# A change to a kernel

A Trainium2 kernel in Tile. Each change is traced through the code before it is run; then its result is given, and at the end why.

## The inputs

From the reference program:

~~~python
D_MODEL = 1024
BATCH = 1
SEQ = 512
DEPTH = 2
N_MIXERS = 2
N_A_LAYERS = (DEPTH + N_MIXERS - 1) // N_MIXERS
N_B_LAYERS = DEPTH // N_MIXERS
A_HEADS = D_MODEL // 128
A_DHEAD = D_MODEL // (2 * A_HEADS)
A_VDIM = 2 * A_DHEAD
Q_BLOCK = 128
R_HEADS = max(4, D_MODEL // 256)
R_DK = D_MODEL // R_HEADS
R_DV = 2 * R_DK
CHUNK = 128
D_FF = 4 * D_MODEL
PLE_DIM = 256
EPS = 1e-6
kernel_name = "hybrid_diffattn_retnet_sqrelu_ple"
_drawn_inputs = setup_inputs
def setup_inputs(seed: int = 0) -> dict:
    key = jax.random.key(seed)
    ks = jax.random.split(key, 24)
    f32 = jnp.float32
    def nrm(k, shape, scale):
        return jax.random.normal(k, shape, f32) * scale
    def gain(k, shape):
        return 1.0 + 0.02 * jax.random.normal(k, shape, f32)
    return {
        "x": nrm(ks[0], (BATCH, SEQ, D_MODEL), 1.0),
        "p": nrm(ks[1], (DEPTH, BATCH, SEQ, PLE_DIM), 1.0),
        "norm_mix": gain(ks[2], (DEPTH, D_MODEL)),
        "norm_mlp": gain(ks[3], (DEPTH, D_MODEL)),
        "norm_pe": gain(ks[4], (DEPTH, D_MODEL)),
        "a_w_qkv": nrm(ks[5], (N_A_LAYERS, D_MODEL, 3 * D_MODEL), D_MODEL ** -0.5),
        "a_w_o": nrm(ks[6], (N_A_LAYERS, A_HEADS * A_VDIM, D_MODEL), (A_HEADS * A_VDIM) ** -0.5),
        "a_g_q": gain(ks[7], (N_A_LAYERS, A_DHEAD)),
        "a_g_k": gain(ks[8], (N_A_LAYERS, A_DHEAD)),
        "a_lam_q1": nrm(ks[9], (N_A_LAYERS, A_DHEAD), 0.1),
        "a_lam_k1": nrm(ks[10], (N_A_LAYERS, A_DHEAD), 0.1),
        "a_lam_q2": nrm(ks[11], (N_A_LAYERS, A_DHEAD), 0.1),
        "a_lam_k2": nrm(ks[12], (N_A_LAYERS, A_DHEAD), 0.1),
        "a_g_sub": gain(ks[13], (N_A_LAYERS, A_VDIM)),
        "r_w_in": nrm(ks[14], (N_B_LAYERS, D_MODEL, 2 * R_HEADS * R_DK + 2 * R_HEADS * R_DV), D_MODEL ** -0.5),
        "r_w_out": nrm(ks[15], (N_B_LAYERS, R_HEADS * R_DV, D_MODEL), (R_HEADS * R_DV) ** -0.5),
        "r_g_gn": gain(ks[16], (N_B_LAYERS, R_DV)),
        "mlp_w1": nrm(ks[17], (DEPTH, D_MODEL, D_FF), D_MODEL ** -0.5),
        "mlp_w2": nrm(ks[18], (DEPTH, D_FF, D_MODEL), 0.5 * D_FF ** -0.5),
        "pe_w_up": nrm(ks[19], (DEPTH, PLE_DIM, D_MODEL), PLE_DIM ** -0.5),
        "pe_w_gate": nrm(ks[20], (DEPTH, D_MODEL, D_MODEL), D_MODEL ** -0.5),
    }
def setup_inputs(seed=0):
    import zlib
    import numpy as np
    out = dict(_drawn_inputs(seed))
    spreads = {}
    factors = {'norm_mlp': 4.381,
     'norm_pe': 64.0,
     'a_g_q': 3.969,
     'a_g_k': 4.388,
     'a_lam_q1': 4.81,
     'a_lam_k1': 8.0,
     'a_g_sub': 3.858,
     'r_g_gn': 58.29,
     'a_lam_q2': 8.0,
     'a_lam_k2': 8.0}
    for name, (base, spread) in spreads.items():
        noise = np.random.default_rng([zlib.crc32(name.encode()), seed]).standard_normal(out[name].shape)
        drawn = base * np.exp(spread * noise) if base else spread * noise
        out[name] = __import__('jax').numpy.asarray(drawn.astype(out[name].dtype))
    for name, factor in factors.items():
        out[name] = (out[name] * factor).astype(out[name].dtype)
    return out
~~~

## The kernel

This version passes the check below.

~~~python
import math
from contextlib import ExitStack
import numpy as np
import concourse.bass as bass
import concourse.tile as tile
from concourse import mybir
from concourse._compat import with_exitstack
F32 = mybir.dt.float32
F32R = mybir.dt.float32r
AF = mybir.ActivationFunctionType
ALU = mybir.AluOpType
AX = mybir.AxisListType
P = 128
T = 512
NT = T // P
D = 1024
KD = D // P
FF = 4096
PLE = 256
AH = 8
DH = 64
RH = 4
RDK = 256
RDV = 512
EPS = 1e-6
LAM_INIT = 0.8 - 0.6 * math.exp(-0.3 * 0)
MASK = 1e38
C_MIX, C_MLP, C_PE = 0, 16, 32
C_GQ, C_GK, C_GSUB, C_GGN, C_LAM = 48, 49, 50, 51, 55
N_SMALL = C_LAM + 256
class Weights:
    def __init__(self, tc, pool, order, ahead):
        self.tc, self.nc, self.pool, self.order, self.ahead = tc, tc.nc, pool, order, ahead
        self.made = []
        self.at = 0
        self.lo_engines = (self.nc.vector,)
        self.parts = 1
    def load(self):
        nc = self.nc
        i = len(self.made)
        src = self.order[i]
        raw = self.pool.tile([P, 1024], F32, name=f"raw{i}", tag="raw", bufs=RAW_BUFS)
        hi = self.pool.tile([P, 1024], F32R, name=f"wh{i}", tag="wh", bufs=W_BUFS)
        lo = self.pool.tile([P, 1024], F32R, name=f"wl{i}", tag="wl", bufs=W_BUFS)
        n = 1024 // self.parts
        for c in range(self.parts):
            s = slice(c * n, c * n + n)
            self.tc.keep_in_program_order(nc.sync.dma_start(out=raw[:, s], in_=src[:, s]))
            nc.scalar.copy(out=hi[:, s], in_=raw[:, s])
            m = n // len(self.lo_engines)
            for j, e in enumerate(self.lo_engines):
                r = slice(c * n + j * m, c * n + j * m + m)
                e.tensor_tensor(out=lo[:, r], in0=raw[:, r], in1=hi[:, r].bitcast(F32), op=ALU.subtract)
        self.made.append((hi, lo))
    def next(self):
        i = self.at
        self.at += 1
        while len(self.made) < min(i + 1 + self.ahead, len(self.order)):
            self.load()
        pair = self.made[i]
        self.made[i] = None
        return pair
RAW_BUFS = 2
W_BUFS = 5
SLOTS = 32
@with_exitstack
def decoder_trunk(ctx: ExitStack, tc, xT, pT, small, dist, decay, ident,
                  w_v, w_qk, w_o, w_up0, w1_0, w2_0, w_g0,
                  w_rv, w_rqk, w_rg, w_ro, w_up1, w1_1, w2_1, w_g1, out):
    nc = tc.nc
    gp = ctx.enter_context(tc.tile_pool(name="gp", bufs=1))
    pp = ctx.enter_context(tc.tile_pool(name="pp", bufs=1, space=bass.MemoryType.PSUM))
    def psum(tag, bufs, name):
        return pp.tile([P, T], F32, name=name, tag=tag, bufs=bufs)
    def ps_mm(name):
        return psum("mm", 3, name)
    def ps_s(name):
        return psum("s", 2, name)
    def ps_tr(name):
        return psum("tr", 2, name)
    def ps_av(name):
        return psum("av", 1, name)
    def load(out, in_):
        tc.keep_in_program_order(nc.sync.dma_start(out=out, in_=in_))
    def slot(name, dt=F32):
        return gp.tile([P, T], dt, name=name, tag="slot", bufs=SLOTS)
    def gate_order(up, g):
        return [up[0], up[1]] + [g[i] for i in range(8)]
    order = []
    order += [w_v[i] for i in range(4)]
    order += [w_qk[i] for i in range(8)]
    order += [w_v[i] for i in range(4, 8)]
    order += [w_qk[i] for i in range(8, 16)]
    order += [w_o[i] for i in range(8)]
    for c in range(4):
        order += [w1_0[8 * c + i] for i in range(8)]
        order += [w2_0[8 * c + i] for i in range(8)]
    order += gate_order(w_up0, w_g0)
    for h in range(RH):
        order += [w_rv[4 * h + i] for i in range(4)]
        order += [w_rqk[4 * h + i] for i in range(4)]
        order += [w_rg[4 * h + i] for i in range(4)]
        order += [w_ro[4 * h + i] for i in range(4)]
    for c in range(4):
        order += [w1_1[8 * c + i] for i in range(8)]
        order += [w2_1[8 * c + i] for i in range(8)]
    order += gate_order(w_up1, w_g1)
    W = Weights(tc, gp, order, W_BUFS - 1)
    def split_into(hi, lo, src, scale=None, lo_engine=None):
        e = lo_engine or nc.vector
        if scale is None:
            nc.scalar.copy(out=hi, in_=src)
            e.tensor_tensor(out=lo, in0=src, in1=hi.bitcast(F32), op=ALU.subtract)
        else:
            nc.scalar.activation(out=hi, in_=src, func=AF.Copy, scale=scale)
            nc.vector.scalar_tensor_tensor(
                out=lo, in0=src, scalar=scale, in1=hi.bitcast(F32), op0=ALU.mult, op1=ALU.subtract
            )
    def hilo(pool, name, src, shape=(P, T), tag=None, bufs=None, scale=None):
        tag = tag or name
        hi = pool.tile(list(shape), F32R, name=name + "h", tag=tag + "h", bufs=bufs)
        lo = pool.tile(list(shape), F32R, name=name + "l", tag=tag + "l", bufs=bufs)
        split_into(hi, lo, src, scale)
        return hi, lo
    def slots(name, src, scale=None, lo_engine=None):
        hi = slot(name + "h", F32R)
        lo = slot(name + "l", F32R)
        split_into(hi, lo, src, scale, lo_engine)
        return hi, lo
    def mm3(ps, a, b, start, stop):
        nc.tensor.matmul(ps, a[0], b[0], start=start, stop=False)
        nc.tensor.matmul(ps, a[0], b[1], start=False, stop=False)
        nc.tensor.matmul(ps, a[1], b[0], start=False, stop=stop)
    def cols(pair, *ix):
        return tuple(t[(slice(None), *ix)] for t in pair)
    def block(pair, k):
        return tuple(t.rearrange("p (a n) -> p a n", a=2)[:, k % 2, :] for t in pair)
    def token(pair, tt):
        return cols(pair, slice(tt * P, tt * P + P))
    def tiles(n, begin, unit, end, late=None):
        i = 0
        if late is not None:
            st = [begin(0), begin(1)]
            for j in range(2):
                for k in range(KD - 1):
                    unit(st[j], j, k)
                if j == 0:
                    late[0]()
            for j in range(2):
                unit(st[j], j, KD - 1)
            late[1]()
            for j in range(2):
                end(st[j], j)
            i = 2
        for j in range(i, n):
            s = begin(j)
            for k in range(KD):
                unit(s, j, k)
            end(s, j)
    def make_z(src, gain_col, k, make=slot):
        zh = make(f"zh{gain_col}_{k}", F32R)
        zl = make(f"zl{gain_col}_{k}", F32R)
        split_into(zh, zl, src, sm[:, gain_col + k : gain_col + k + 1])
        return zh, zl
    def squares(acc, src, k):
        if k == 0:
            nc.scalar.activation(out=acc, in_=src, func=AF.Square)
        else:
            sq = slot("sq")
            nc.scalar.activation(out=sq, in_=src, func=AF.Square)
            nc.gpsimd.tensor_tensor(out=acc, in0=acc, in1=sq, op=ALU.add)
    def inverse_rms(rs, ps, n):
        nc.scalar.activation(out=rs, in_=ps, func=AF.Sqrt, bias=eps, scale=1.0 / n)
        nc.vector.reciprocal(out=rs, in_=rs)
    def column_sums(ps, pair):
        nc.tensor.matmul(ps, ones_r, pair[0], start=True, stop=False)
        nc.tensor.matmul(ps, ones_r, pair[1], start=False, stop=True)
    def rs_rows(acc, name):
        rs = slot(name)
        st = {}
        def first():
            st["ps"] = ps_av(name + "p")
            column_sums(st["ps"], slots(name + "s", acc))
        def second():
            inverse_rms(rs, st["ps"], D)
        return (first, second), rs
    def rst_columns(acc, rst, name):
        ps = ps_tr(name)
        for tt in range(NT):
            nc.tensor.matmul(ps[:, tt : tt + 1], acc[:, tt * P : tt * P + P], ones[:, 0:1], start=True, stop=True)
        nc.vector.tensor_scalar(
            out=rst, in0=ps[:, 0:NT], scalar1=1.0 / D, scalar2=EPS, op0=ALU.mult, op1=ALU.add
        )
        nc.gpsimd.tensor_tensor(out=rst, in0=rst, in1=mhalf[:, 0:NT], op=ALU.pow)
    sm = gp.tile([P, N_SMALL], F32, name="sm")
    load(sm, small)
    eps = gp.tile([P, 1], F32, name="eps")
    nc.vector.memset(eps, EPS)
    ones = gp.tile([P, P], F32, name="ones")
    nc.vector.memset(ones, 1.0)
    ones_r = gp.tile([P, P], F32R, name="ones_r")
    nc.scalar.copy(out=ones_r, in_=ones)
    mhalf = gp.tile([P, 8], F32, name="mhalf")
    nc.vector.memset(mhalf, -0.5)
    acc = slot("acc_a")
    z = []
    W.parts = 2
    for k in range(KD):
        t = slot(f"xin{k}")
        load(t, xT[k])
        z.append(make_z(t, C_MIX, k))
        squares(acc, t, k)
        if k % 2 == 0:
            W.load()
            W.parts = 1
    with tc.tile_pool(name="at", bufs=1) as ap:
        rst = ap.tile([P, NT], F32, name="rst")
        v = {}
        def put_v(ps, b, tt):
            for j in range(2):
                v[2 * b + j, tt] = hilo(
                    ap, f"v{b}{tt}{j}", ps[:, j * 256 : j * 256 + 256], shape=(P, 256), tag="v", bufs=10,
                    scale=rst[:, tt : tt + 1],
                )
        pv = [ps_mm(f"pv{tt}") if tt < 3 else ps_av(f"pv{tt}") for tt in range(NT)]
        for k in range(KD):
            if k % 2 == 0:
                w = W.next()
            for tt in range(NT):
                mm3(pv[tt], token(z[k], tt), block(w, k), k == 0, k == KD - 1)
        rst_columns(acc, rst, "prst0")
        W.lo_engines = (nc.gpsimd, nc.vector)
        idn = ap.tile([P, P], F32, name="idn")
        load(idn, ident)
        dst = ap.tile([P, T], F32, name="dst")
        load(dst, dist)
        tc.keep_in_program_order(nc.scalar.preload_act_table_set("natural_log_exp_and_others"))
        lp = ap.tile([P, 2, DH], F32, name="lp")
        lamv = sm[:, C_LAM : C_LAM + 256].rearrange("p (a b d) -> p a b d", a=2, b=2)
        nc.vector.tensor_tensor(out=lp, in0=lamv[:, :, 0, :], in1=lamv[:, :, 1, :], op=ALU.mult)
        ls = ap.tile([P, 2], F32, name="ls")
        nc.vector.tensor_reduce(out=ls, in_=lp, axis=AX.X, op=ALU.add)
        nc.scalar.activation(out=ls, in_=ls, func=AF.Exp)
        nlam = ap.tile([P, 1], F32, name="nlam")
        nc.vector.tensor_tensor(out=nlam, in0=ls[:, 1:2], in1=ls[:, 0:1], op=ALU.subtract)
        nc.vector.tensor_scalar(out=nlam, in0=nlam, scalar1=-LAM_INIT, scalar2=None, op0=ALU.add)
        gq = ap.tile([P, 1], F32, name="gq")
        nc.vector.tensor_scalar(out=gq, in0=sm[:, C_GQ : C_GQ + 1], scalar1=-(DH ** -0.5), scalar2=None, op0=ALU.mult)
        gk = sm[:, C_GK : C_GK + 1]
        gs = ap.tile([P, 1], F32, name="gs")
        nc.vector.tensor_scalar(out=gs, in0=sm[:, C_GSUB : C_GSUB + 1], scalar1=1.0 - LAM_INIT, scalar2=None, op0=ALU.mult)
        for tt in range(NT):
            put_v(pv[tt], 0, tt)
        qkt, res, eT, po, oT = {}, {}, {}, {}, {}
        aT, bias, mn, su = {}, {}, {}, {}
        def norm_qk(ps, g, tt):
            sq = slot("qks")
            nc.scalar.activation(out=sq, in_=ps, func=AF.Square, scale=rst[:, tt : tt + 1])
            t = slot("qkt")
            nc.scalar.activation(out=t, in_=ps, func=AF.Copy, scale=rst[:, tt : tt + 1])
            r = ap.tile([P, 8], F32, name="qkr", tag="qkr", bufs=3)
            nc.vector.tensor_reduce(out=r, in_=sq.rearrange("p (a d) -> p a d", a=8), axis=AX.X, op=ALU.add)
            nc.vector.tensor_scalar(out=r, in0=r, scalar1=1.0 / DH, scalar2=EPS, op0=ALU.mult, op1=ALU.add)
            y = ap.tile([P, 8], F32, name="qky", tag="qky", bufs=3)
            nc.scalar.activation(out=y, in_=r, func=AF.Ln)
            nc.scalar.activation(out=y, in_=y, func=AF.Exp, scale=-0.5)
            u = ap.tile([P, 8], F32, name="qku", tag="qku", bufs=3)
            nc.vector.tensor_tensor(out=u, in0=y, in1=y, op=ALU.mult)
            nc.vector.tensor_tensor(out=u, in0=u, in1=r, op=ALU.mult)
            nc.vector.tensor_scalar(out=u, in0=u, scalar1=-0.5, scalar2=1.5, op0=ALU.mult, op1=ALU.add)
            nc.vector.tensor_tensor(out=r, in0=y, in1=u, op=ALU.mult)
            qkt[g, tt] = t, r
        def scale_qk(g, tt):
            t, r = qkt[g, tt]
            a = t.rearrange("p (a d) -> p a d", a=8)
            (
                nc.vector.tensor_tensor(
                    out=a, in0=a, in1=r.rearrange("p (a o) -> p a o", o=1).broadcast_to([P, 8, DH]), op=ALU.mult
                )
            )
        def turn_qk(g, tt):
            if tt == 0:
                for what in "qk":
                    for part in "hl":
                        res[g, what, part] = ap.tile(
                            [P, 2, T], F32R, name=f"{what}{part}{g}", tag=f"{what}{part}", bufs=2
                        )
            tf = qkt.pop((g, tt))[0]
            pt = ps_tr(f"ptqk{g}{tt}")
            for j in range(4):
                nc.tensor.transpose(pt[:, j * P : j * P + P], tf[:, j * P : j * P + P], idn)
            for n, (what, gain) in enumerate((("q", gq), ("k", gk))):
                split_into(
                    res[g, what, "h"][:, :, tt * P : tt * P + P],
                    res[g, what, "l"][:, :, tt * P : tt * P + P],
                    pt[:, 2 * n * P : 2 * n * P + 2 * P].rearrange("p (a n) -> p a n", a=2),
                    gain,
                )
        def scores(h, i):
            g, j = h // 2, h % 2
            q = (res[g, "q", "h"][:, j, :], res[g, "q", "l"][:, j, :])
            k = (res[g, "k", "h"][:, j, :], res[g, "k", "l"][:, j, :])
            if i == 0:
                bias[h] = ap.tile([P, T], F32, name="bias", tag="bias", bufs=2)
                nc.gpsimd.tensor_scalar(
                    out=bias[h], in0=dst, scalar1=2.0 ** (-8.0 * (h + 1) / AH), scalar2=0.0, op0=ALU.mult, op1=ALU.add
                )
                mn[h] = ap.tile([P, NT, 2], F32, name="mn", tag="mn", bufs=3)
                su[h] = ap.tile([P, NT, 2], F32, name="su", tag="su", bufs=3)
            n = P * (i + 1)
            es = (ap.tile([P, n], F32, name=f"e{i}", tag=f"e{i}", bufs=4), slot("es")[:, 0:n])
            pss = [ps_s(f"ps{h}{i}{c}") for c in range(2)]
            for m in range(3):
                for c in range(2):
                    rows = slice(DH * c, DH * c + DH)
                    a = q[1 if m == 2 else 0][rows, i * P : i * P + P]
                    b = k[1 if m == 1 else 0][rows, 0:n]
                    nc.tensor.matmul(pss[c][:, 0:n], a, b, start=m == 0, stop=m == 2)
            for c in range(2):
                nc.vector.tensor_tensor_reduce(
                    out=es[c], in0=pss[c][:, 0:n], in1=bias[h][:, T - n : T], op0=ALU.add, op1=ALU.min,
                    scale=1.0, scalar=3e38, accum_out=mn[h][:, i, c : c + 1],
                )
                nc.scalar.activation(
                    out=es[c], in_=es[c], func=AF.Exp, scale=-1.0, bias=mn[h][:, i, c : c + 1],
                    accum_out=su[h][:, i, c : c + 1],
                )
            nc.vector.reciprocal(out=su[h][:, i, :], in_=su[h][:, i, :])
            nc.vector.tensor_scalar(
                out=es[1], in0=es[1], scalar1=su[h][:, i, 1:2], scalar2=nlam, op0=ALU.mult, op1=ALU.mult
            )
            nc.vector.scalar_tensor_tensor(
                out=es[0], in0=es[0], scalar=su[h][:, i, 0:1], in1=es[1], op0=ALU.mult, op1=ALU.add
            )
            eT[h, i] = es[0]
        def turn_a(h, kt):
            n = T - kt * P
            pt = ps_tr(f"pt{h}{kt}")
            for i in range(kt, NT):
                nc.tensor.transpose(pt[:, (i - kt) * P : (i - kt + 1) * P], eT[h, i][:, kt * P : kt * P + P], idn)
            aT[h, kt] = hilo(ap, f"aT{kt}", pt[:, 0:n], shape=(P, n), bufs=1 if kt < 2 else 2)
        def values(h, kt):
            if kt == 0:
                po[h] = ps_s(f"po{h}") if h == AH - 1 else ps_av(f"po{h}")
            j = h % 2
            mm3(
                po[h][:, kt * P : T], cols(v[h // 2, kt], slice(j * P, j * P + P)), aT.pop((h, kt)),
                kt == 0, kt == NT - 1,
            )
            if kt == NT - 1:
                sq = slot("osq")
                nc.scalar.activation(out=sq, in_=po[h], func=AF.Square)
                po[h] = po[h], sq, slots(f"osq{h}", sq, lo_engine=getattr(nc, E_OSQ))
        def sub_norm(h):
            ps, sq, pair = po.pop(h)
            pn = ps_tr(f"pn{h}")
            column_sums(pn, pair)
            nc.scalar.activation(out=sq, in_=pn, func=AF.Ln, bias=eps, scale=1.0 / P)
            nc.scalar.activation(out=sq, in_=sq, func=AF.Exp, scale=-0.5)
            nc.vector.scalar_tensor_tensor(out=sq, in0=ps, scalar=gs, in1=sq, op0=ALU.mult, op1=ALU.mult)
            oT[h] = slots(f"oT{h}", sq)
        plan = []
        def place(pos, fn, *args):
            plan.append((pos, len(plan), fn, args))
        cur = {}
        def token_unit(what, b, tt, k):
            if tt == 0 and k == 0:
                cur["blk"] = [W.next() for _ in range(4)]
            if k == 0:
                cur[tt] = (ps_s if (what, b) == ("qk", 0) and tt < 2 else ps_mm)(f"p{what}{b}{tt}")
            mm3(cur[tt], token(z[k], tt), block(cur["blk"][k // 2], k), k == 0, k == KD - 1)
            if k == KD - 1:
                (put_v if what == "v" else norm_qk)(cur[tt], b, tt)
        pos = 0
        qk_at = {}
        for what, b in (("qk", 0), ("qk", 1), ("v", 1), ("qk", 2), ("qk", 3)):
            if what == "qk":
                qk_at[b] = pos
            for tt in range(NT):
                for k in range(KD):
                    p = tt * KD + k if tt < 2 else 2 * KD + 4 * (k // 2) + 2 * (tt % 2) + k % 2
                    place(pos + p, token_unit, what, b, tt, k)
            pos += NT * KD
        x, zn = [], []
        st = {"w": {}, "ps": {}}
        def out_unit(half, m, j):
            if (half, m // 2) not in st["w"]:
                st["w"][half, m // 2] = W.next()
            if j == 0:
                st["ps"][m] = ps_mm(f"po{half}{m}_") if half == 0 or m != 3 else ps_s(f"po{half}{m}_")
            o = (m % 2) * 512 + j * P
            ps = st["ps"][m]
            mm3(ps, cols(st["w"][half, m // 2], slice(o, o + P)), oT[4 * half + j], j == 0, j == 3)
            if j == 3:
                if half == 0:
                    t = slot(f"x{m}")
                    load(t, xT[m])
                    x.append(t)
                nc.vector.tensor_tensor(out=x[m], in0=x[m], in1=ps, op=ALU.add)
                if half == 1:
                    if m == 0:
                        st["acc"] = slot("acc_0")
                    zn.append(make_z(x[m], C_MLP, m))
                    squares(st["acc"], x[m], m)
        for m in range(KD):
            for j in range(4):
                place(pos, out_unit, 0, m, j)
                pos += 1
        for js in ((0, 1), (2,), (3,)):
            for m in range(4):
                for j in js:
                    place(pos, out_unit, 1, m, j)
                    pos += 1
        for m in range(4, KD):
            for j in range(4):
                place(pos, out_unit, 1, m, j)
                pos += 1
        for g in range(4):
            s = qk_at[g]
            for tt in range(NT):
                e = s + (7, 15, 30, 34)[tt]
                place(e + L_SCALE, scale_qk, g, tt)
                place(e + L_TURN, turn_qk, g, tt)
                for j in range(2):
                    place(e + L_S + 2 * j, scores, 2 * g + j, tt)
            t0 = s + NT * KD - 1 + L_T[g]
            for j in range(2):
                for kt in range(NT):
                    tp = t0 + L_HEAD[g] * j + L_KT[g] * kt
                    place(tp, turn_a, 2 * g + j, kt)
                    place(tp + L_AV[g], values, 2 * g + j, kt)
                place(tp + L_AV[g] + L_N, sub_norm, 2 * g + j)
        for _, _, fn, args in sorted(plan, key=lambda s: s[:2]):
            fn(*args)
        z, acc = zn, st["acc"]
        W.lo_engines = (nc.vector,)
    def mlp(z, acc, layer):
        late, rs = rs_rows(acc, f"rsm{layer}")
        nacc = None
        zn = []
        with tc.tile_pool(name=f"mlp{layer}", bufs=1) as mp:
            for c in range(4):
                hs = []
                def begin(f):
                    return W.next(), ps_mm(f"ph{layer}{c}{f}")
                def unit(s, f, k):
                    mm3(s[1], cols(s[0], slice(k * P, k * P + P)), z[k], k == 0, k == KD - 1)
                def end(s, f):
                    t = mp.tile([P, T], F32, name="ht", tag="ht", bufs=3)
                    nc.vector.scalar_tensor_tensor(out=t, in0=s[1], scalar=0.0, in1=rs, op0=ALU.max, op1=ALU.mult)
                    nc.scalar.activation(out=t, in_=t, func=AF.Square)
                    hs.append(hilo(mp, "h", t, bufs=12))
                tiles(8, begin, unit, end, late if c == 0 else None)
                for m in range(KD):
                    w = W.next()
                    ps = ps_mm(f"py{layer}{c}{m}")
                    for f in range(8):
                        mm3(ps, cols(w, slice(f * P, f * P + P)), hs[f], f == 0, f == 7)
                    nc.vector.tensor_tensor(out=x[m], in0=x[m], in1=ps, op=ALU.add)
                    if c == 3:
                        if m == 0:
                            nacc = slot(f"acc_p{layer}")
                        zn.append(make_z(x[m], C_PE + 8 * layer, m))
                        squares(nacc, x[m], m)
        return zn, nacc
    z, acc = mlp(z, acc, 0)
    def gated_embedding(z, acc, layer, last, make=slot):
        late, rs = rs_rows(acc, f"rsp{layer}")
        st = {"acc": None}
        zn = []
        with tc.tile_pool(name=f"gate{layer}", bufs=1) as ap:
            p32 = ap.tile([P, 2, T], F32, name="p32")
            load(p32, pT[layer])
            p = [hilo(ap, f"p{j}", p32[:, j, :]) for j in range(2)]
            wu = [W.next() for _ in range(2)]
            def begin(m):
                pu = ps_tr(f"pu{layer}{m}")
                for j in range(2):
                    o = (m % 4) * 256 + j * P
                    mm3(pu, cols(wu[m // 4], slice(o, o + P)), p[j], j == 0, j == 1)
                return W.next(), ps_mm(f"pg{layer}{m}"), pu
            def parts(m):
                return 2 if last and m == KD - 1 else 1
            def unit(s, m, k):
                n = T // parts(m)
                for c in range(parts(m)):
                    if parts(m) == 1:
                        mm3(s[1], cols(s[0], slice(k * P, k * P + P)), z[k], k == 0, k == KD - 1)
            def end(s, m):
                w, pg, pu = s
                n = T // parts(m)
                for c in range(parts(m)):
                    r = slice(c * n, c * n + n)
                    if parts(m) > 1:
                        for k in range(KD):
                            mm3(pg[:, r], cols(w, slice(k * P, k * P + P)), cols(z[k], r), k == 0, k == KD - 1)
                    t = ap.tile([P, T], F32, name="gt", tag="gt", bufs=3)
                    nc.vector.tensor_tensor(out=t[:, r], in0=pg[:, r], in1=rs[:, r], op=ALU.mult)
                    nc.scalar.activation(out=t[:, r], in_=t[:, r], func=AF.Sigmoid)
                    nc.vector.tensor_tensor(out=t[:, r], in0=pu[:, r], in1=t[:, r], op=ALU.mult)
                    nc.vector.tensor_tensor(out=x[m][:, r], in0=x[m][:, r], in1=t[:, r], op=ALU.add)
                    if last:
                        nc.sync.dma_start(out=out[m][:, r], in_=x[m][:, r])
                if not last:
                    if m == 0:
                        st["acc"] = slot(f"acc_m{layer}")
                    zn.append(make_z(x[m], C_MIX + 8, m, make))
                    squares(st["acc"], x[m], m)
            tiles(KD, begin, unit, end, late)
        return zn, st["acc"]
    with tc.tile_pool(name="zp", bufs=1) as zp:
        def zslot(name, dt):
            return zp.tile([P, T], dt, name=name, tag="z", bufs=16)
        z, acc = gated_embedding(z, acc, 0, False, zslot)
        late, rs = rs_rows(acc, "rsr")
        zn = []
        with tc.tile_pool(name="ret", bufs=1) as ap:
            rst = ap.tile([P, NT], F32, name="rst1")
            def late_first():
                rst_columns(acc, rst, "prst1")
                late[0]()
            for h in range(RH):
                dec = ap.tile([P, T], F32, name="dec", tag="dec", bufs=2)
                load(dec, decay[h])
                blk = [W.next() for _ in range(4)]
                v = []
                def begin(tt):
                    return ps_mm(f"rv{h}{tt}")
                def unit(ps, tt, k):
                    mm3(ps, token(z[k], tt), block(blk[k // 2], k), k == 0, k == KD - 1)
                def end(ps, tt):
                    v.append(hilo(ap, "rv", ps, bufs=5, scale=rst[:, tt : tt + 1]))
                tiles(NT, begin, unit, end, (late_first, late[1]) if h == 0 else None)
                qk = []
                for n in range(4):
                    w = W.next()
                    ps = ps_mm(f"rqk{h}{n}")
                    for k in range(KD):
                        mm3(ps, cols(w, slice(k * P, k * P + P)), z[k], k == 0, k == KD - 1)
                    t = ap.tile([P, T], F32, name="rt", tag="rt", bufs=4)
                    nc.vector.tensor_tensor(out=t, in0=ps, in1=rs, op=ALU.mult)
                    qk.append(slots("rqk", t))
                sc = []
                for jt in range(NT):
                    n = T - jt * P
                    ps = ps_s(f"rs{h}{jt}")
                    for dt in range(2):
                        mm3(
                            ps[:, 0:n], cols(qk[2 + dt], slice(jt * P, jt * P + P)), cols(qk[dt], slice(jt * P, T)),
                            dt == 0, dt == 1,
                        )
                    t = ap.tile([P, T], F32, name="rt", tag="rt", bufs=4)
                    nc.vector.tensor_tensor(out=t[:, 0:n], in0=ps[:, 0:n], in1=dec[:, 0:n], op=ALU.mult)
                    sc.append(hilo(ap, f"sc{jt}", t[:, 0:n], shape=(P, n), bufs=1))
                os_ = []
                oacc = slot("oacc")
                for et in range(4):
                    ps = ps_tr(f"ro{h}{et}")
                    for jt in range(NT):
                        mm3(ps[:, jt * P : T], cols(v[jt], slice(et * P, et * P + P)), sc[jt], jt == 0, jt == NT - 1)
                    o = slot("ro")
                    nc.scalar.copy(out=o, in_=ps)
                    squares(oacc, ps, et)
                    os_.append(o)
                go = []
                ro = slot("ror")
                ohl = slots("oacc", oacc)
                ts = []
                def gated(et):
                    o = os_[et]
                    nc.vector.scalar_tensor_tensor(
                        out=o, in0=o, scalar=sm[:, C_GGN + et : C_GGN + et + 1], in1=ro, op0=ALU.mult, op1=ALU.mult
                    )
                    nc.gpsimd.tensor_tensor(out=o, in0=o, in1=ts[et], op=ALU.mult)
                    go.append(slots("go", o))
                for et in range(4):
                    w = W.next()
                    ps = ps_mm(f"rg{h}{et}")
                    for k in range(KD):
                        mm3(ps, cols(w, slice(k * P, k * P + P)), z[k], k == 0, k == KD - 1)
                        if (et, k) == (1, 1):
                            pn = ps_av(f"rn{h}")
                            column_sums(pn, ohl)
                            inverse_rms(ro, pn, RDV)
                    t = ap.tile([P, T], F32, name="rt", tag="rt", bufs=4)
                    nc.vector.tensor_tensor(out=t, in0=ps, in1=rs, op=ALU.mult)
                    nc.scalar.activation(out=t, in_=t, func=AF.Silu)
                    ts.append(t)
                    if et > 0:
                        gated(et - 1)
                gated(3)
                pss, ws = {}, {}
                def out_unit(m, j):
                    if m % 2 == 0 and j == 0:
                        ws[m // 2] = W.next()
                    if j == 0:
                        pss[m] = ps_s(f"rx{h}{m}") if m in (3, 4) else ps_mm(f"rx{h}{m}")
                    o = (m % 2) * 512 + j * P
                    mm3(pss[m], cols(ws[m // 2], slice(o, o + P)), go[j], j == 0, j == 3)
                    if j == 3:
                        nc.vector.tensor_tensor(out=x[m], in0=x[m], in1=pss[m], op=ALU.add)
                        if h == RH - 1:
                            if m == 0:
                                pss["acc"] = slot("acc_1")
                            zn.append(make_z(x[m], C_MLP + 8, m))
                            squares(pss["acc"], x[m], m)
                for js in (range(3), range(3, 4)):
                    for m in range(4):
                        for j in js:
                            out_unit(m, j)
                for m in range(4, KD):
                    for j in range(4):
                        out_unit(m, j)
            z, acc = zn, pss["acc"]
    z, acc = mlp(z, acc, 1)
    gated_embedding(z, acc, 1, True)
L_SCALE = 3
L_TURN = 6
L_S = 11
L_T = (21, 21, 21, 19)
L_HEAD = (16, 16, 16, 2)
L_KT = (3, 3, 3, 3)
L_AV = (5, 5, 5, 4)
L_N = 4
E_OSQ = "vector"
def _moving(w):
    n = w.shape[1] // 512
    return w.reshape(4, 2, P, n, 512).transpose(3, 0, 2, 1, 4).reshape(4 * n, P, 1024)
def _still(w, m):
    k = w.shape[0] // P
    n = w.shape[1] // P
    return w.reshape(k, P, n // m, m, P).transpose(2, 1, 3, 0, 4).reshape(n // m, P, m * k * P)
def _layout(a):
    a = {k: np.asarray(v) for k, v in a.items()}
    f = {}
    x = a["x"][0]
    f["xT"] = x.T.reshape(KD, P, T)
    f["pT"] = a["p"][:, 0].transpose(0, 2, 1).reshape(2, 2, P, T).transpose(0, 2, 1, 3)
    def col(v):
        return v.reshape(-1, P).T
    lam = np.concatenate([a[n][0] for n in ("a_lam_q1", "a_lam_k1", "a_lam_q2", "a_lam_k2")])
    f["small"] = np.concatenate(
        [col(a["norm_mix"]), col(a["norm_mlp"]), col(a["norm_pe"]), col(np.tile(a["a_g_q"][0], 2)),
         col(np.tile(a["a_g_k"][0], 2)), col(a["a_g_sub"][0]), col(a["r_g_gn"][0]),
         np.broadcast_to(lam, (P, 256))], axis=1)
    rel = np.arange(P)[:, None] - (np.arange(T)[None, :] - (T - P))
    f["dist"] = np.where(rel >= 0, rel, MASK).astype(np.float32)
    gamma = 1.0 - 2.0 ** (-5.0 - np.arange(RH))
    fwd = np.arange(T)[None, :] - np.arange(P)[:, None]
    f["decay"] = np.where(
        fwd >= 0, np.exp(np.maximum(fwd, 0)[None] * np.log(gamma)[:, None, None]) * RDK ** -0.5, 0.0
    ).astype(np.float32)
    f["ident"] = np.eye(P, dtype=np.float32)
    wq = a["a_w_qkv"][0]
    f["w_v"] = _moving(wq[:, 2 * D :])
    f["w_qk"] = _moving(
        np.concatenate([wq[:, o + 256 * g : o + 256 * g + 256] for g in range(4) for o in (0, D)], axis=1))
    f["w_o"] = np.concatenate([_still(a["a_w_o"][0][512 * i : 512 * i + 512], 2) for i in range(2)])
    for i in range(2):
        f[f"w_up{i}"] = _still(a["pe_w_up"][i], 4)
        w1, w2 = a["mlp_w1"][i], a["mlp_w2"][i]
        f[f"w1_{i}"] = _still(w1, 1)
        f[f"w2_{i}"] = np.concatenate([_still(w2[1024 * c : 1024 * c + 1024], 1) for c in range(4)])
        f[f"w_g{i}"] = _still(a["pe_w_gate"][i], 1)
    wr = a["r_w_in"][0]
    f["w_rv"] = _moving(wr[:, 2 * D : 4 * D])
    f["w_rqk"] = np.concatenate(
        [_still(wr[:, o + RDK * h : o + RDK * h + RDK], 1) for h in range(RH) for o in (0, D)])
    f["w_rg"] = _still(wr[:, 4 * D :], 1)
    f["w_ro"] = np.concatenate([_still(a["r_w_out"][0][512 * h : 512 * h + 512], 2) for h in range(RH)])
    return f
_ORDER = ["xT", "pT", "small", "dist", "decay", "ident", "w_v", "w_qk", "w_o", "w_up0", "w1_0", "w2_0", "w_g0",
          "w_rv", "w_rqk", "w_rg", "w_ro", "w_up1", "w1_1", "w2_1", "w_g1"]
def kernel(**inputs):
    import concourse.bacc as bacc
    from concourse.bass_utils import run_bass_kernel_spmd
    nc = bacc.Bacc("TRN2", target_bir_lowering=False, num_devices=1)
    laid = _layout(inputs)
    arrays, args = {}, []
    for name in _ORDER:
        a = np.ascontiguousarray(laid[name])
        arrays[f"in_{name}"] = a
        args.append(nc.dram_tensor(f"in_{name}", a.shape, mybir.dt.from_np(a.dtype), kind="ExternalInput").ap())
    out = nc.dram_tensor("out_xT", (KD, P, T), F32, kind="ExternalOutput").ap()
    with tile.TileContext(nc) as tc:
        decoder_trunk(tc, *args, out)
    r = run_bass_kernel_spmd(nc, [arrays], core_ids=[0])
    got = r.results[0]["out_xT"]
    return np.ascontiguousarray(got.reshape(D, T).T).reshape(1, T, D)
~~~

## The check

Each version is built for the chip and then run in the instruction-level simulator with its race detector on. The run must end, and the outputs must be finite and agree with the reference within bounds. A version can fail by a data race, a semaphore race, a deadlock, NaN or inf, wrong values, a read of memory that it has not written, or a refusal by the build. The simulator fills memory that was never written with NaN and refuses most reads of bytes that still belong to an earlier tile. Tile gives a tile its slot at its first write; tiles of one tag take their slots in the order in which the code first writes them, while other ready work may be reordered; a deadlock over slots is found when the kernel is built.

## Change 1, to the kernel above

~~~diff
--- before.py
+++ after.py
@@ -46,7 +46,10 @@
         for c in range(self.parts):
             s = slice(c * n, c * n + n)
             self.tc.keep_in_program_order(nc.sync.dma_start(out=raw[:, s], in_=src[:, s]))
-            nc.scalar.copy(out=hi[:, s], in_=raw[:, s])
+            if i == 0:
+                nc.vector.tensor_copy(out=hi[:, s], in_=raw[:, s])
+            else:
+                nc.scalar.copy(out=hi[:, s], in_=raw[:, s])
             m = n // len(self.lo_engines)
             for j, e in enumerate(self.lo_engines):
                 r = slice(c * n + j * m, c * n + j * m + m)
@@ -137,14 +140,14 @@
         return tuple(t.rearrange("p (a n) -> p a n", a=2)[:, k % 2, :] for t in pair)
     def token(pair, tt):
         return cols(pair, slice(tt * P, tt * P + P))
-    def tiles(n, begin, unit, end, late=None):
+    def tiles(n, begin, unit, end, late=None, late_at=0):
         i = 0
         if late is not None:
             st = [begin(0), begin(1)]
             for j in range(2):
                 for k in range(KD - 1):
                     unit(st[j], j, k)
-                if j == 0:
+                if j == late_at:
                     late[0]()
             for j in range(2):
                 unit(st[j], j, KD - 1)
@@ -434,6 +437,10 @@
             fn(*args)
         z, acc = zn, st["acc"]
         W.lo_engines = (nc.vector,)
+    def embedding(pl, layer):
+        p32 = pl.tile([P, 2, T], F32, name=f"p32_{layer}", tag="p32")
+        load(p32, pT[layer])
+        return [hilo(pl, f"p{layer}{j}", p32[:, j, :], tag=f"p{j}") for j in range(2)]
     def mlp(z, acc, layer):
         late, rs = rs_rows(acc, f"rsm{layer}")
         nacc = None
@@ -449,7 +456,7 @@
                     t = mp.tile([P, T], F32, name="ht", tag="ht", bufs=3)
                     nc.vector.scalar_tensor_tensor(out=t, in0=s[1], scalar=0.0, in1=rs, op0=ALU.max, op1=ALU.mult)
                     nc.scalar.activation(out=t, in_=t, func=AF.Square)
-                    hs.append(hilo(mp, "h", t, bufs=12))
+                    hs.append(hilo(mp, "h", t, bufs=10))
                 tiles(8, begin, unit, end, late if c == 0 else None)
                 for m in range(KD):
                     w = W.next()
@@ -463,35 +470,30 @@
                         zn.append(make_z(x[m], C_PE + 8 * layer, m))
                         squares(nacc, x[m], m)
         return zn, nacc
-    z, acc = mlp(z, acc, 0)
-    def gated_embedding(z, acc, layer, last, make=slot):
+    def gated_embedding(z, acc, p, layer, last, make=slot):
         late, rs = rs_rows(acc, f"rsp{layer}")
         st = {"acc": None}
         zn = []
         with tc.tile_pool(name=f"gate{layer}", bufs=1) as ap:
-            p32 = ap.tile([P, 2, T], F32, name="p32")
-            load(p32, pT[layer])
-            p = [hilo(ap, f"p{j}", p32[:, j, :]) for j in range(2)]
             wu = [W.next() for _ in range(2)]
             def begin(m):
                 pu = ps_tr(f"pu{layer}{m}")
                 for j in range(2):
                     o = (m % 4) * 256 + j * P
                     mm3(pu, cols(wu[m // 4], slice(o, o + P)), p[j], j == 0, j == 1)
-                return W.next(), ps_mm(f"pg{layer}{m}"), pu
-            def parts(m):
-                return 2 if last and m == KD - 1 else 1
+                return W.next(), ps_mm(f"pg{layer}{m}") if whole(m) else None, pu
+            def whole(m):
+                return not last or m < KD - 1
             def unit(s, m, k):
-                n = T // parts(m)
-                for c in range(parts(m)):
-                    if parts(m) == 1:
-                        mm3(s[1], cols(s[0], slice(k * P, k * P + P)), z[k], k == 0, k == KD - 1)
+                if whole(m):
+                    mm3(s[1], cols(s[0], slice(k * P, k * P + P)), z[k], k == 0, k == KD - 1)
             def end(s, m):
                 w, pg, pu = s
-                n = T // parts(m)
-                for c in range(parts(m)):
-                    r = slice(c * n, c * n + n)
-                    if parts(m) > 1:
+                n = T if whole(m) else T // 2
+                for c in range(0, T, n):
+                    r = slice(c, c + n)
+                    if not whole(m):
+                        pg = ps_mm(f"pg{layer}{m}{c}")
                         for k in range(KD):
                             mm3(pg[:, r], cols(w, slice(k * P, k * P + P)), cols(z[k], r), k == 0, k == KD - 1)
                     t = ap.tile([P, T], F32, name="gt", tag="gt", bufs=3)
@@ -511,7 +513,10 @@
     with tc.tile_pool(name="zp", bufs=1) as zp:
         def zslot(name, dt):
             return zp.tile([P, T], dt, name=name, tag="z", bufs=16)
-        z, acc = gated_embedding(z, acc, 0, False, zslot)
+        with tc.tile_pool(name="pl0", bufs=1) as pl:
+            p = embedding(pl, 0)
+            z, acc = mlp(z, acc, 0)
+            z, acc = gated_embedding(z, acc, p, 0, False, zslot)
         late, rs = rs_rows(acc, "rsr")
         zn = []
         with tc.tile_pool(name="ret", bufs=1) as ap:
@@ -530,7 +535,7 @@
                     mm3(ps, token(z[k], tt), block(blk[k // 2], k), k == 0, k == KD - 1)
                 def end(ps, tt):
                     v.append(hilo(ap, "rv", ps, bufs=5, scale=rst[:, tt : tt + 1]))
-                tiles(NT, begin, unit, end, (late_first, late[1]) if h == 0 else None)
+                tiles(NT, begin, unit, end, (late_first, late[1]) if h == 0 else None, late_at=1)
                 qk = []
                 for n in range(4):
                     w = W.next()
@@ -612,8 +617,10 @@
                     for j in range(4):
                         out_unit(m, j)
             z, acc = zn, pss["acc"]
-    z, acc = mlp(z, acc, 1)
-    gated_embedding(z, acc, 1, True)
+    with tc.tile_pool(name="pl1", bufs=1) as pl:
+        p = embedding(pl, 1)
+        z, acc = mlp(z, acc, 1)
+        gated_embedding(z, acc, p, 1, True)
 L_SCALE = 3
 L_TURN = 6
 L_S = 11
~~~

### Trace

1. The diff, hunk by hunk.
 - `Weights.load`: for `i == 0` the `hi` copy moves from `nc.scalar.copy` to `nc.vector.tensor_copy` (tags raw, wh, wl).
 - `tiles`: new `late_at=0`; `late[0]()` runs after column `j == late_at`.
 - New `embedding(pl, layer)`: tile p32 plus tags p0h, p0l, p1h, p1l.
 - `mlp`: tags hh and hl go from 12 bufs to 10.
 - `gated_embedding`: takes `p`; `whole(m)` replaces `parts(m)`; the last tile takes one "mm" PSUM tile per half.
 - Layer 0: pool pl0 inside zp, with `mlp` now inside zp as well.
 - Retention: `late_at=1`.
 - Layer 1: pool pl1 around `mlp` and `gated_embedding`.

2. First weight tile. `i = len(self.made)` is 0 for the whole first call, which runs with `W.parts = 2`: c=0 covers columns 0:512, c=1 covers 512:1024. Each trip does DMA raw, then `nc.vector.tensor_copy(out=hi[:, s], in_=raw[:, s])`, then the subtract over the same 512 columns (`lo_engines` is one engine, m = 512). All of `hi` and `lo` is written before use. Is the operand legal? Both are SBUF tiles, same shape, starting at partition 0; VectorE already writes F32R tiles through the `lo` subtract.
 The copy and the subtract are neighbours on one engine with a read after write. The Trainium skill's VectorE page warns that the pipeline drain does not protect this. Tile tracks the dependency on `hi` and generates the semaphore, so it closes.

3. Rounding of that copy. Could VectorE leave `hi` unrounded, so that `lo` becomes zero? The output dtype is F32R and the input F32, so this is a dtype-converting copy, and the `lo` path already relies on VectorE output in F32R. The Trainium skill does not say how F32R rounds. Whatever is stored, `lo` is raw minus the stored `hi`, and only one tile (k = 0 and 1 of the first value block) is touched. A small residue of doubt stays here.

4. `tiles` with `late_at`. In mlp and gate the default 0 gives the old order. In retention h=0: begin(0), begin(1); seven units for j=0; seven for j=1; then `j == late_at` with j=1, so `late_first` runs once; then the two k=7 units; then `late[1]`; then the ends. Is `rst` written before `end` reads `scale=rst[:, tt : tt + 1]`? Yes, by `rst_columns` inside `late_first`. `st["ps"]` exists before `second`. For h=1..3 `late` is None and `late_at` is never read.
 PSUM: two mm tiles, one tr tile, one av tile. The tr slots come from the gate's `pu` tiles, released by earlier VectorE reads. No cycle.

5. Space during mlp 0, in bytes per partition.
 gp: 32 slots × 2048 = 65536; raw 8192; wh and wl 20480 each; sm 1248 (padded); eps 32; ones and ones_r 512 each; mhalf 32. Sum 117024.
 zp: 16 × 2048 = 32768. pl0: 4096 + 4 × 2048 = 12288. mlp: ht 6144, hh and hl 10 × 2048 × 2 = 40960, sum 47104.
 Total 209184, against 208 KiB = 212992. With 12 bufs it would have been 217376, so the reduction is needed.
 As a cross-check, the attention phase of the passing code: v 20480, q/k tiles 32768, bias 4096, dst 2048, e0..e3 20480, aT 13312, small tiles 1664; sum 94848, plus gp 211872. That larger sum already builds, so 209184 closes it.

6. Other phases. Gate 0 has 117024 + 32768 + 12288 + 6144, smaller. Retention opens after pl0 closes: gp + zp + about 42 KiB, unchanged. mlp 1 lacks zp, so it is smaller than mlp 0.

7. Ten h slots: can the build deadlock? c=0 writes eight. In c=1, f=0 and f=1 take the two free ones. f=2 needs the slot of c=0's `hs[0]`, whose last reader is the m=7 group `mm3(ps, ..., hs[f], ...)`, earlier in program order on TensorE. That group needs `w2` tile 7, whose load and split were written at most four `W.next` calls ahead, hence earlier than the write of f=2. Its PSUM tile is freed by the additions into `x`, which do not need h. The wait therefore points backwards only. For c=2 and c=3 the ring of ten turns the same way. Eight live tiles fit in ten.

8. The early p32 load. `load(p32, pT[layer])` is kept in program order on the sync queue and lands in bytes that belonged to the attention pool. It must wait for those tiles, and later weight DMAs wait behind it. Does the end of attention need any weight behind it? The last `W.next` of `w_o` had already run `load` four tiles ahead, so every attention weight was issued before p32. The wait has no path back. For layer 1 the bytes belonged to zp or ret; their last readers are retention work whose weights were likewise issued earlier. Tile orders reuse against the releases.

9. The embedding operands. `hilo(pl, f"p{layer}{j}", p32[:, j, :], tag=f"p{j}")` gives `hi` and `lo` of [128, 512], tags p0h, p0l, p1h, p1l, one buffer each, written once per pool. `begin` reads `p[j]` through the parameter `p`. pl0 and pl1 stay open until after `gated_embedding`, so the tiles live to their last read. The loop variable `p` in the attention plan is finished by then, so the rebinding does no harm. Both calls pass (z, acc, p, layer, last[, make]) in the right order.

10. zp opened early. The z tiles are first written in gate 0, sixteen in sixteen buffers (eight pairs), and read through retention. mlp 0 still reads z from slots and produces `zn` with the default `slot`. The sequence of first writes in tag "slot" is unchanged because the embedding uses none.

11. Last gate tile. `return W.next(), ps_mm(...) if whole(m) else None, pu` parses as a three-element tuple. For layer 1, m=7: pg is None, and `unit` skips. In `end`, n = 256 and c = 0, 256. Each trip makes a fresh mm tile, writes `pg[:, r]` with start at k=0 and stop at k=7, and reads only `pg[:, r]`. Unwritten columns are never read. `start` of the second half clears bits in a different bank from the first, so overlap of TensorE and VectorE is across banks. Names `pg170` and `pg17256` differ from `pg10`..`pg16`.
 For m<7 or layer 0: n = 512, one trip, r = 0:512, pg from `begin`. The mm ring of three is freed by the multiply reading pg. In `tiles`, the first two begins are m=0 and m=1, both whole. Output DMAs cover 0:256 and 256:512 of tile 7.

12. Weighing. No fault was found. The space closes at 209184 bytes below a phase that already builds; the h ring waits backwards only; the halved PSUM tiles are fully written where read. The riskiest new access is the p32 DMA into reused attention bytes at the head of the ordered sync queue, closed by `while len(self.made) < min(i + 1 + self.ahead, len(self.order))`, which has put every needed weight before it. The remaining doubt is the F32R behaviour of the VectorE copy. The forecast is a pass.

Verdict before the run: it passes the check (chance of passing: 90 in 100).

### Result

The version passed the check.

## Why change 1 passed

A near version was refused by the build:

~~~text
ValueError: Not enough space for pool "mlp0" with 54 kb per partition, max_allocated=0 in MemoryType.SB. There was 49.5625 kb per partition left
  Pool allocated at kernel.py:448
  line 693, in kernel: decoder_trunk(tc, *args, out)
~~~

From that version to this one:

~~~diff
--- before.py
+++ after.py
@@ -457,5 +457,5 @@
                     nc.vector.scalar_tensor_tensor(out=t, in0=s[1], scalar=0.0, in1=rs, op0=ALU.max, op1=ALU.mult)
                     nc.scalar.activation(out=t, in_=t, func=AF.Square)
-                    hs.append(hilo(mp, "h", t, bufs=12))
+                    hs.append(hilo(mp, "h", t, bufs=10))
                 tiles(8, begin, unit, end, late if c == 0 else None)
                 for m in range(KD):
~~~

The tightest new place is SBUF while `mlp` for layer 0 runs. The change moves that call inside `zp` (16 tiles of 2048 bytes, 32768) and `pl0` (p32 4096 plus four tiles of 2048, 12288). Both now sit under `mlp0`, where neither stood before.

By the printed shapes `gp` takes 117024, so 162080 bytes precede `mlp0`. The deciding rule comes from the message: a pool must fit in the space left, which was 49.5625 kb.

The near version has `bufs=12`: hh and hl take 2 × 12 × 2048 = 49152 and ht takes 6144, together 55296, the message's 54 kb. That is 4.4375 kb too many. With `hs.append(hilo(mp, "h", t, bufs=10))` the pool needs 40960 + 6144 = 47104, or 46 kb, leaving 3.5625 kb.

In the kernel before the change `bufs=12` was protected because `mlp` ran with neither `zp` nor `pl0` open.

Ten buffers still suffice: eight h tiles are live per block. The ninth and tenth go to the next block's f = 0 and 1, and f = 2 waits only for earlier matmuls on `hs[0]`.

The trace in hindsight. The forecast was right. Step 5 decided it: it gave 217376 for twelve buffers against 209184 for ten, and the refusal confirms that the larger does not fit. Recounted, the 54 kb request equals its 55296 bytes. The message implies 162080 + 50752 = 212832 available by that count, 160 bytes under the 212992 used; the printed text does not explain the gap, and it changes nothing.

Steps 3 and 12 left the F32R output of the VectorE copy open; the result settles it for the check only, and on a chip it was not run. Step 7's ring of ten is borne out by the build.

To carry over. When a change widens a pool's lifetime so that it encloses another phase, add up every pool open in that phase in bytes. If buffers were cut to make room, check that the remaining count still covers the live tiles and that each slot wait points backwards.
